# On-chip broadcast of the first two heads' forget sums for layer 1's attention, and a new order for the first two expert pairs in the MoE

A Trainium2 kernel in raw Bass, reviewed for correctness before it was run.

## The reference

~~~python
import jax, jax.numpy as jnp
from jax import lax
import numpy as np
D_MODEL = 1024
BATCH = 1
SEQ = 256
DEPTH = 2
N_META = 16
N_A_LAYERS = DEPTH // 2
N_B_LAYERS = DEPTH - N_A_LAYERS
M_HEADS = 4
M_DV = D_MODEL // M_HEADS
M_DK = M_DV // 2
M_CHUNK = 64
GATE_CAP = 15.0
M_PROJ = 2 * M_HEADS * M_DK + 2 * D_MODEL + 2 * M_HEADS
F_HEADS = 16
F_HD = D_MODEL // F_HEADS
Q_BLOCK = 128
N_GROUPS = 4
EXP_PER_GROUP = 4
N_EXPERTS = N_GROUPS * EXP_PER_GROUP
TOP_K_IN_GROUP = 2
D_EXPERT = D_MODEL // 4
EPS = 1e-6
NEG = -1e30
kernel_name = "mlstm_fox_yoco_hmoe_trunk"
def rmsnorm(x, g):
    xf = x.astype(jnp.float32)
    y = xf * lax.rsqrt(jnp.mean(xf * xf, axis=-1, keepdims=True) + EPS)
    return (y * g.astype(jnp.float32)).astype(x.dtype)
def _heads(t, n, d):
    b, l = t.shape[:2]
    return t.reshape(b, l, n, d).transpose(0, 2, 1, 3)
def mlstm_mixer(h, w_in, b_gate, g_out, w_out):
    B, L, _ = h.shape
    f32 = jnp.float32
    qk_w = M_HEADS * M_DK
    proj = h @ w_in
    q, k, v, o, gates = jnp.split(proj, [qk_w, 2 * qk_w, 2 * qk_w + D_MODEL, 2 * qk_w + 2 * D_MODEL], axis=-1)
    gates = gates.astype(f32) + b_gate.astype(f32)
    gates = GATE_CAP * jnp.tanh(gates / GATE_CAP)
    i_pre = gates[..., :M_HEADS].transpose(0, 2, 1)
    log_f = jax.nn.log_sigmoid(gates[..., M_HEADS:]).transpose(0, 2, 1)
    pad = M_CHUNK - N_META
    def pad_seq(t, val=0.0):
        return jnp.pad(t, [(0, 0), (0, 0), (pad, 0)] + [(0, 0)] * (t.ndim - 3), constant_values=val)
    q = pad_seq(_heads(q, M_HEADS, M_DK).astype(f32) * (M_DK ** -0.5))
    k = pad_seq(_heads(k, M_HEADS, M_DK).astype(f32))
    v = pad_seq(_heads(v, M_HEADS, M_DV).astype(f32))
    li = pad_seq(i_pre, NEG)
    lf = pad_seq(log_f, 0.0)
    Lp = L + pad
    NC = Lp // M_CHUNK
    def chunk(t):
        return t.reshape(t.shape[:2] + (NC, M_CHUNK) + t.shape[3:])
    q, k, v, li, lf = chunk(q), chunk(k), chunk(v), chunk(li), chunk(lf)
    b = jnp.cumsum(lf, axis=-1)
    g_tot = b[..., -1]
    a = g_tot[..., None] - b + li
    m_loc = jnp.max(a, axis=-1)
    wts = jnp.exp(a - m_loc[..., None])
    kv_loc = jnp.einsum('bhncd,bhnce->bhnde', k * wts[..., None], v)
    n_loc = jnp.einsum('bhncd,bhnc->bhnd', k, wts)
    def step(carry, inp):
        c_prev, n_prev, m_prev = carry
        g, m_l, kv_l, n_l = inp
        m_new = jnp.maximum(g + m_prev, m_l)
        s_old = jnp.exp(g + m_prev - m_new)
        s_loc = jnp.exp(m_l - m_new)
        c_new = s_old[..., None, None] * c_prev + s_loc[..., None, None] * kv_l
        n_new = s_old[..., None] * n_prev + s_loc[..., None] * n_l
        return (c_new, n_new, m_new), (c_prev, n_prev, m_prev)
    init = (jnp.zeros((B, M_HEADS, M_DK, M_DV), f32), jnp.zeros((B, M_HEADS, M_DK), f32),
            jnp.zeros((B, M_HEADS), f32))
    mv = lambda t: jnp.moveaxis(t, 2, 0)
    _, (c_st, n_st, m_st) = lax.scan(step, init, (mv(g_tot), mv(m_loc), mv(kv_loc), mv(n_loc)))
    c_st = jnp.moveaxis(c_st, 0, 2)
    n_st = jnp.moveaxis(n_st, 0, 2)
    m_st = jnp.moveaxis(m_st, 0, 2)
    causal = jnp.tril(jnp.ones((M_CHUNK, M_CHUNK), bool))
    dmat = jnp.where(causal, b[..., :, None] - b[..., None, :] + li[..., None, :], NEG)
    bq = b + m_st[..., None]
    m_t = jnp.maximum(jnp.max(dmat, axis=-1), bq)
    s_mat = jnp.einsum('bhncd,bhnsd->bhncs', q, k) * jnp.exp(dmat - m_t[..., None])
    inter = jnp.exp(bq - m_t)
    num = (jnp.einsum('bhncs,bhnse->bhnce', s_mat, v)
           + inter[..., None] * jnp.einsum('bhncd,bhnde->bhnce', q, c_st))
    den = s_mat.sum(-1) + inter * jnp.einsum('bhncd,bhnd->bhnc', q, n_st)
    hout = num / jnp.maximum(jnp.abs(den), jnp.exp(-m_t))[..., None]
    hout = hout.reshape(B, M_HEADS, Lp, M_DV)[:, :, pad:].transpose(0, 2, 1, 3)
    hout = rmsnorm(hout.astype(h.dtype), g_out)
    hout = hout * jax.nn.sigmoid(o.astype(f32)).astype(h.dtype).reshape(B, L, M_HEADS, M_DV)
    return hout.reshape(B, L, D_MODEL) @ w_out
def shared_kv(s, g_kv, w_kv, b_fg, g_k):
    h = rmsnorm(s, g_kv)
    k, v, f_pre = jnp.split(h @ w_kv, [D_MODEL, 2 * D_MODEL], axis=-1)
    k = rmsnorm(_heads(k, F_HEADS, F_HD), g_k)
    v = _heads(v, F_HEADS, F_HD)
    log_f = jax.nn.log_sigmoid(f_pre.astype(jnp.float32) + b_fg.astype(jnp.float32))
    F = jnp.cumsum(log_f, axis=1).transpose(0, 2, 1)
    return k, v, F
def fox_mixer(h, w_q, g_q, w_o, k, v, F):
    B, S, _ = h.shape
    L = k.shape[2]
    q = rmsnorm(_heads(h @ w_q, F_HEADS, F_HD), g_q) * (F_HD ** -0.5)
    nb = S // Q_BLOCK
    qb = q.reshape(B, F_HEADS, nb, Q_BLOCK, F_HD).transpose(2, 0, 1, 3, 4)
    fqb = F[:, :, N_META:].reshape(B, F_HEADS, nb, Q_BLOCK).transpose(2, 0, 1, 3)
    qpos = (N_META + jnp.arange(S, dtype=jnp.int32)).reshape(nb, Q_BLOCK)
    kpos = jnp.arange(L, dtype=jnp.int32)
    def block(args):
        qi, fi, pi = args
        s = (jnp.einsum('bhqd,bhkd->bhqk', qi, k).astype(jnp.float32)
             + fi[..., None] - F[:, :, None, :])
        s = jnp.where(kpos[None, :] <= pi[:, None], s, NEG)
        p = jax.nn.softmax(s, axis=-1).astype(v.dtype)
        return jnp.einsum('bhqk,bhkd->bhqd', p, v)
    o = lax.map(block, (qb, fqb, qpos))
    o = o.transpose(1, 0, 3, 2, 4).reshape(B, S, D_MODEL)
    return o @ w_o
def hier_moe(h, w_group, b_group, w_router, b_router, w_gate, w_up, w_down):
    shp = h.shape
    x = h.reshape(-1, D_MODEL)
    T = x.shape[0]
    f32 = jnp.float32
    gl = (x @ w_group).astype(f32) + b_group.astype(f32)
    top_g = jnp.argmax(gl, axis=-1)
    p_g = jnp.take_along_axis(jax.nn.softmax(gl, axis=-1), top_g[:, None], axis=-1)
    el = ((x @ w_router).astype(f32) + b_router.astype(f32)).reshape(T, N_GROUPS, EXP_PER_GROUP)
    el_g = jnp.take_along_axis(el, top_g[:, None, None], axis=1)[:, 0]
    top_v, top_i = lax.top_k(el_g, TOP_K_IN_GROUP)
    p_e = jax.nn.softmax(top_v, axis=-1) * p_g
    eidx = top_g[:, None] * EXP_PER_GROUP + top_i
    gates = (jax.nn.one_hot(eidx, N_EXPERTS, dtype=f32) * p_e[..., None]).sum(1).astype(x.dtype)
    y = jnp.zeros_like(x)
    for grp in range(N_GROUPS):
        sl = slice(grp * EXP_PER_GROUP, (grp + 1) * EXP_PER_GROUP)
        hg = jnp.einsum('td,edf->tef', x, w_gate[sl])
        hu = jnp.einsum('td,edf->tef', x, w_up[sl])
        act = jax.nn.silu(hg) * hu * gates[:, sl, None]
        y = y + jnp.einsum('tef,efd->td', act, w_down[sl])
    return y.reshape(shp)
def setup_inputs(seed: int = 0) -> dict:
    key = jax.random.key(seed)
    ks = jax.random.split(key, 24)
    f32 = jnp.float32
    def nrm(k, shape, fan):
        return jax.random.normal(k, shape, f32) * (fan ** -0.5)
    def gain(k, shape):
        return 1.0 + 0.02 * jax.random.normal(k, shape, f32)
    NA, NB = N_A_LAYERS, N_B_LAYERS
    kb1, kb2 = jax.random.split(ks[4])
    m_b_gate = jnp.concatenate([
        -2.0 + 0.5 * jax.random.normal(kb1, (NA, M_HEADS), f32),
        jax.random.uniform(kb2, (NA, M_HEADS), f32, 3.0, 6.0)], axis=-1)
    return {
        "x": jax.random.normal(ks[0], (BATCH, SEQ, D_MODEL), f32),
        "meta_tokens": jax.random.normal(ks[1], (N_META, D_MODEL), f32),
        "norm_mix": gain(ks[2], (DEPTH, D_MODEL)),
        "norm_ffn": gain(ks[3], (DEPTH, D_MODEL)),
        "m_w_in": nrm(ks[5], (NA, D_MODEL, M_PROJ), D_MODEL),
        "m_b_gate": m_b_gate,
        "m_g_out": gain(ks[6], (NA, M_HEADS, M_DV)),
        "m_w_out": nrm(ks[7], (NA, D_MODEL, D_MODEL), D_MODEL),
        "kv_norm": gain(ks[8], (D_MODEL,)),
        "kv_w": nrm(ks[9], (D_MODEL, 2 * D_MODEL + F_HEADS), D_MODEL),
        "kv_b_f": jax.random.uniform(ks[10], (F_HEADS,), f32, 1.0, 6.0),
        "k_norm": gain(ks[11], (F_HD,)),
        "f_w_q": nrm(ks[12], (NB, D_MODEL, D_MODEL), D_MODEL),
        "f_q_norm": gain(ks[13], (NB, F_HD)),
        "f_w_o": nrm(ks[14], (NB, D_MODEL, D_MODEL), D_MODEL),
        "moe_w_group": nrm(ks[15], (DEPTH, D_MODEL, N_GROUPS), D_MODEL),
        "moe_b_group": 0.01 * jax.random.normal(ks[16], (DEPTH, N_GROUPS), f32),
        "moe_w_router": nrm(ks[17], (DEPTH, D_MODEL, N_EXPERTS), D_MODEL),
        "moe_b_router": 0.01 * jax.random.normal(ks[18], (DEPTH, N_EXPERTS), f32),
        "moe_w_gate": nrm(ks[19], (DEPTH, N_EXPERTS, D_MODEL, D_EXPERT), D_MODEL),
        "moe_w_up": nrm(ks[20], (DEPTH, N_EXPERTS, D_MODEL, D_EXPERT), D_MODEL),
        "moe_w_down": nrm(ks[21], (DEPTH, N_EXPERTS, D_EXPERT, D_MODEL), D_EXPERT),
    }
def reference(x, meta_tokens, norm_mix, norm_ffn, m_w_in, m_b_gate, m_g_out, m_w_out,
              kv_norm, kv_w, kv_b_f, k_norm, f_w_q, f_q_norm, f_w_o,
              moe_w_group, moe_b_group, moe_w_router, moe_b_router,
              moe_w_gate, moe_w_up, moe_w_down):
    B = x.shape[0]
    meta = jnp.broadcast_to(meta_tokens[None].astype(x.dtype), (B, N_META, D_MODEL))
    h = jnp.concatenate([meta, x], axis=1)
    k_sh = v_sh = F_sh = None
    for l in range(DEPTH):
        if l < N_A_LAYERS:
            h = h + mlstm_mixer(rmsnorm(h, norm_mix[l]), m_w_in[l], m_b_gate[l], m_g_out[l], m_w_out[l])
        else:
            if l == N_A_LAYERS:
                k_sh, v_sh, F_sh = shared_kv(h, kv_norm, kv_w, kv_b_f, k_norm)
                h = h[:, N_META:]
            j = l - N_A_LAYERS
            h = h + fox_mixer(rmsnorm(h, norm_mix[l]), f_w_q[j], f_q_norm[j], f_w_o[j], k_sh, v_sh, F_sh)
        h = h + hier_moe(rmsnorm(h, norm_ffn[l]), moe_w_group[l], moe_b_group[l], moe_w_router[l],
                         moe_b_router[l], moe_w_gate[l], moe_w_up[l], moe_w_down[l])
    return h
_drawn_inputs = setup_inputs
def setup_inputs(seed=0):
    import zlib
    import numpy as np
    out = dict(_drawn_inputs(seed))
    spreads = {}
    factors = {'kv_norm': 5.565, 'k_norm': 4.201, 'f_q_norm': 7.382}
    for name, (base, spread) in spreads.items():
        noise = np.random.default_rng([zlib.crc32(name.encode()), seed]).standard_normal(out[name].shape)
        drawn = base * np.exp(spread * noise) if base else spread * noise
        out[name] = __import__('jax').numpy.asarray(drawn.astype(out[name].dtype))
    for name, factor in factors.items():
        out[name] = (out[name] * factor).astype(out[name].dtype)
    return out
~~~

## The kernel before

This version passed the check below.

Parts that the change does not touch are left out, as marked.

~~~python
import concourse.bass as bass
from concourse import mybir
from contextlib import ExitStack
F32 = mybir.dt.float32
BF16 = mybir.dt.bfloat16
I32 = mybir.dt.int32
ALU = mybir.AluOpType
ACT = mybir.ActivationFunctionType
AX = mybir.AxisListType
P = 128
D = 1024
KB = D // P
SEQ = 256
META = 16
NT = SEQ + META
EPS = 1e-6
NEG = -1e30
TILES = [(0, 128, META), (1, 128, META + 128), (2, META, 0)]
KTILES = [(0, 128, 0), (1, 128, 128), (2, META, 256)]
TILES0 = [(0, 128, META), (1, META, 0), (2, 128, META + 128)]
TILES1 = [(0, 128, META), (1, 128, META + 128)]
MH, MDK, MDV = 4, 128, 256
GATE_CAP = 15.0
FH, FHD = 16, 64
NE, NG, EPG = 16, 4, 4
FE = 256
CAP = 64
NPAIR = NE // 2
NSLOT = NE * CAP
HALF_CAP = CAP // 2
OVF_MAX = 15
HALF = D // 2
UC = 256
RING = 12
PU = 6
NXG = 3
NY = 3
LIVE = 2048.0
MIX0, MIX1, FFN0, FFN1, KVN, GOUT = 0, 8, 16, 24, 32, 40
def build(nc, io, out):
    ctx = ExitStack()
    with ctx:
        def sb(name, shape, dt=F32):
            return ctx.enter_context(nc.sbuf_tensor(name, shape, dt))
        sems = {}
        def sem(name):
            if name not in sems:
                sems[name] = ctx.enter_context(nc.semaphore(name))
# ... lines 49 to 57 left out
        sgoT = gate_area[:, 0:KB * NT].rearrange("p (j t) -> p j t", t=NT)
        cspB = gate_area[:, :].rearrange("p (h t) -> p h t", t=NT)
        WL, WL2 = 2 * NT - P, 3 * NT - 3 * P
        wflat = hxT[:, 2, :]
# ... lines 62 to 112 left out
        pair_ones = sb("pair_ones", [P, P])
        sel4 = sb("sel4", [32 + MH, MH, P])
        ones16 = sb("ones16", [P, NE])
        eps_col = sb("eps_col", [P, 1])
# ... lines 117 to 134 left out
        RW, RC = 33, 32
# ... lines 136 to 144 left out
        row_m = tok_flat[32:32 + MH, D + 2 * NT:D + 3 * NT]
        f_z, f_a, f_m, f_sp, f_csp, f_one = [tok_flat[0:FH, D + i * NT:D + (i + 1) * NT] for i in range(6)]
        oT = tok_flat[:, 0:KB * SEQ].rearrange("p (j q) -> p j q", q=SEQ)
        cspD = [tok_flat[:, 2 * D + i * 2 * (META + P):2 * D + (i + 1) * 2 * (META + P)]
# ... lines 149 to 162 left out
        RAW, FOLD, IDX = 288, 384, 496
        SPREAD = (5, 6, 7, 0)
# ... lines 165 to 193 left out
        bank = [ctx.enter_context(nc.psum_tensor(f"bank{i}", [P, 512], F32)) for i in range(8)]
        xs = [nc.dram_tensor(f"xs{l}", [n_, D], F32, kind="Internal").ap() for l, n_ in ((0, NT), (1, SEQ))]
        cs_dram = nc.dram_tensor("cs_dram", [FH, NT], F32, kind="Internal").ap()
        PH = {"q0": 4, "k0": 4, "v0": 8, "o0": 8, "out0": 8, "kqv1": 24, "out1": 8}
        PHASES = ["q0", "k0", "v0", "o0", "out0", "kqv1", "out1"]
        PROJ = ["q0", "k0", "v0", "o0", "kqv1"]
# ... lines 200 to 205 left out
        U_MOE = [U_FIRST["out0"] + 4, U_FIRST["out1"] + 4]
        w_in, kv_w = io["m_w_in"][0], io["kv_w"]
        SRC = {"q0": [(w_in, 0)], "k0": [(w_in, 512)], "v0": [(w_in, 1024)], "o0": [(w_in, 2048)],
# ... lines 209 to 218 left out
        BESIDE = [[u_ + 2 * PU, u_ + 2 * PU + 1, u_ + 2 * PU + 4] for u_ in U_MOE]
# ... lines 220 to 245 left out
        TR = ["vt0"]
        ORDER = {"proj": PROJ, "tr": TR}
# ... lines 248 to 297 left out
        UNITS = [(1, 0), (1, 1), (0, 0), (0, 1)]
        OP, OD = 7, 9
        block = ctx.enter_context(nc.Block())
        @block.sync
        def _(sp):
            def slot_is_free(s):
# ... lines 304 to 315 left out
                for ph in PROJ:
                    if U_FIRST[ph] <= old < U_FIRST[ph] + PH[ph] // 2:
                        last = max(c for c in range(PH[ph]) if unit_of(ph, c)[0] == old)
                        sp.wait_ge(*done("proj", ph, last + 1))
                for l in (0, 1):
# ... lines 321 to 323 left out
                    for b in range(NPAIR):
                        for par in (0, 1):
                            g, u_, d = expert_units(l, b, par)
                            if old in (g, u_):
                                sp.wait_ge(*in_layer("gu_done", l, max(b + 1, 2)))
                            if old == d:
                                sp.wait_ge(*in_layer("down_done", l, max(2 * b + 2, 4)))
            def load_units(ph):
                for i in range(PH[ph] // 2):
# ... lines 333 to 336 left out
                    if s == 0:
                        h0, h1 = slice(0, KB // 2), slice(KB // 2, KB)
                        src = w[:, c0:c0 + UC].rearrange("(k p) c -> p k c", k=KB)
                        sp.dma_start(unit(s)[:, h0, :], src[:, h0, :]).then_inc(sem("unit0_first"), 16)
                        sp.dma_start(unit(s)[:, h1, :], src[:, h1, :]).then_inc(arrived(s)[0], 16)
                        continue
                    sp.dma_start(unit(s), w[:, c0 + u_ * UC:c0 + (u_ + 1) * UC].rearrange("(k p) c -> p k c", k=KB)) \
                        .then_inc(arrived(s)[0], 16)
            def load_moe(l):
                def gate_up(b, pars=(0, 1)):
                    for par in pars:
                        for s, w in zip(expert_units(l, b, par), (io["moe_w_gate"], io["moe_w_up"])):
# ... lines 349 to 351 left out
                def down(b, pars=(0, 1)):
                    for par in pars:
                        s = expert_units(l, b, par)[2]
                        slot_is_free(s)
                        sp.dma_start(unit_flat(s),
                                     io["moe_w_down"][l, 2 * b + par, :, :].rearrange("(p f) d -> p (f d)", f=2)) \
                            .then_inc(arrived(s)[0], 16)
                gate_up(0)
                gate_up(1)
                if l == 0:
                    gate_up(2, (0,))
                down(0)
                down(1)
                if l == 1:
                    gate_up(2, (0,))
                down(2, (0,))
                for b in range(2, NPAIR):
                    gate_up(b, [par for par in (0, 1) if not beside(b, par)])
                    if b >= 3:
                        down(b - 1, [par for par in (0, 1) if not beside(b - 1, par)])
# ... lines 372 to 395 left out
            with nc.allow_non_contiguous_dma(reason="small parameter vectors"):
# ... lines 397 to 407 left out
                for l in (0, 1):
                    sp.dma_start(w_rt[:, l, :, 0:NG], io["moe_w_group"][l].rearrange("(k p) c -> p k c", k=KB)) \
                        .then_inc(sem("small2_loaded"), 16)
                    sp.dma_start(w_rt[:, l, :, NG:NG + NE], io["moe_w_router"][l].rearrange("(k p) c -> p k c", k=KB)) \
                        .then_inc(sem("small2_loaded"), 16)
                    sp.dma_start(b_rt[:, l, 0:NG], io["moe_b_group"][l].partition_broadcast(P)) \
                        .then_inc(sem("small2_loaded"), 16)
                    sp.dma_start(b_rt[:, l, NG:NG + NE], io["moe_b_router"][l].partition_broadcast(P)) \
                        .then_inc(sem("small2_loaded"), 16)
            for ph in PHASES[3:5]:
# ... lines 418 to 432 left out
        def _(pool):
# ... lines 434 to 450 left out
            const(pool.memset(negsel[:, :, :], 0.0))
            const(pool.memset(sel4[0:MH, :, :], 0.0))
            const(pool.memset(pair_ones[:, :], 1.0))
            const(pool.memset(onesb[:, :], 1.0))
# ... lines 455 to 460 left out
            const(pool.affine_select(out=mask_st[:, :], in_=mask_st[:, :], compare_op=ALU.is_ge, fill=NEG, base=0,
                                     pattern=[[1, NT]], channel_multiplier=-1))
            const(pool.affine_select(out=sel4[0:MH, :, :], in_=sel4[0:MH, :, :], compare_op=ALU.not_equal, fill=1.0,
                                     base=0, pattern=[[-1, MH], [0, P]], channel_multiplier=1))
            const(pool.affine_select(out=pair_ones[:, 0:64], in_=pair_ones[:, 0:64], compare_op=ALU.is_ge, fill=0.0,
# ... lines 466 to 528 left out
                        pool.wait_ge(*in_layer("tx_done", l, 2 * (b - NXG) + 2))
                    pool.indirect_dma_start(
                        out=xg[b % NXG], out_offset=None, in_=xs[l],
                        in_offset=bass.IndirectOffsetOnAxis(ap=idx[:, b:b + 1], axis=0)) \
                        .then_inc(sem(f"x_in{b % NXG}"), 16)
                pool.wait_ge(*in_layer("ktot_ready", l, 1))
                k_n = pool.value_load(tbl[0:1, 0:1], min_val=0, max_val=OVF_MAX)
                with pool.If(k_n > 0):
                    with pool.Fori(1, OVF_MAX + 1) as k:
                        with pool.If(k_n >= k):
                            pool.wait_ge(sem(f"ov_dve{l}"), OD * k - (OD - 2))
                            alone(pool)
                            pool.indirect_dma_start(
                                out=xg[0][0:CAP, :], out_offset=None, in_=xs[l],
                                in_offset=bass.IndirectOffsetOnAxis(ap=oidx[0:CAP, 0:1], axis=0)) \
                                .then_inc(sem(f"ox_in{l}"), 16)
                            pool.wait_ge(sem(f"ov_dve{l}"), OD * k)
                            alone(pool)
            moe(0)
            pool.wait_ge(sem("csp1_ready"), 1)
            pool.dma_start(cs_dram, f_csp).then_inc(sem("cs_out"), 16)
            pool.wait_ge(sem("cs_out"), 16)
            for i in range(4):
                pool.dma_start(cspB[:, 4 * i:4 * i + 4, :], cs_dram[4 * i:4 * i + 4, :].partition_broadcast(P)) \
                    .then_inc(sem(f"cspB_ready{i}"), 16)
            for a in range(1, KB):
                pool.wait_ge(sem(f"cspB_ready{a // 2}"), 16)
                if a >= 3:
                    pool.wait_ge(sem("score_ready"), 4 * (a - 1))
                heads = cspB[:, 2 * a:2 * a + 2, :]
                wide = [P, 2, META + P]
                pool.tensor_tensor(heads[:, :, META + P:NT], heads[:, :, META + P:NT],
                                   mask_w[:, META:META + P].unsqueeze(1).to_broadcast([P, 2, P]), ALU.add) \
                    .then_inc(sem("csp_masked"), 1)
                pool.tensor_tensor(cspD[a % 2], heads[:, :, 0:META + P],
                                   mask_w[:, :].unsqueeze(1).to_broadcast(wide), ALU.add).then_inc(sem("csp_masked"), 1)
                pool.wait_ge(sem("csp_masked"), 2 * a)
            moe(1)
        @block.scalar
        def _(act):
            chain = [0]
            def link(ins):
                chain[0] += 1
                ins.then_inc(sem("act_chain"), 1)
                act.wait_ge(sem("act_chain"), chain[0])
            def load_exp_ln():
                act.preload_act_table_set("natural_log_exp_and_others")
# ... lines 576 to 590 left out
            for k in range(KB):
                act.wait_ge(sem("hT_in"), k + 1)
                act.activation(sgoT[:, k, :], hT[:, k, :], ACT.Copy, scale=gT[:, MIX0 + k:MIX0 + k + 1]) \
                    .then_inc(sem("xT_norm0"), 1)
            for k in range(KB):
                act.activation(xT[:, k, :], hT[:, k, :], ACT.Square).then_inc(sem("sq_norm0"), 1)
            act.wait_ge(sem("ssq_norm0"), KB)
            act.activation(rsB[64:65, :], bank[4][64:65, 0:NT], ACT.Copy).then_inc(sem("rs_norm0"), 1)
            act.wait_ge(sem("srow_mm"), 1)
            link(act.activation(rsB[:, :], bank[5][:, 0:NT], ACT.Ln, bias=eps_col[:, :], scale=1.0 / D))
# ... lines 601 to 606 left out
            def keys(j):
                act.wait_ge(*done("proj", "k0", j + 1))
                act.activation(kT[:, j, :], bank[j % 2][:, 0:NT], ACT.Copy).then_inc(sem(f"proj_read{j % 2}"), 1)
            keys(0)
            act.wait_ge(sem("gate_rows_dve"), 2)
# ... lines 612 to 622 left out
            for j in range(8):
                act.wait_ge(*done("tr", "vt0", j + 1))
                src = bank[2 + j % 2][:, 0:384].rearrange("p (t c) -> p t c", t=3)
                c = slice(j * P, (j + 1) * P)
                act.activation(v0[:, 0:2, c], src[:, 0:2, :], ACT.Copy)
                act.activation(v0[0:META, 2, c], src[0:META, 2, :], ACT.Copy) \
                    .then_inc(sem(f"tr_read{j % 2}"), 1)
            def out_gate(j):
# ... lines 631 to 654 left out
            def moe(l):
# ... lines 656 to 663 left out
                def part_rows(p):
                    c0, w = part_cols(l, p)
                    act.wait_ge(*in_layer("logits_mm", l, p + 1))
                    act.activation(lgT[:, c0 - off:c0 - off + w], bank[4 + p][:, 0:w], ACT.Copy).then_inc(sem("lgT_ready"), 1)
                    act.wait_ge(*in_layer("lg_tr", l, p + 1))
                    ts = part_tiles(l, p)
# ... lines 670 to 674 left out
                    for t, rows, _ in ts:
                        act.wait_ge(*in_layer("xr_tr", l, 2 * t + 2))
                        home = rows_home(l, t).rearrange("p (q c) -> p q c", q=KB)
                        for half in (0, 1):
                            b = bank[(0 if l == 0 and t == 1 else 6) + half]
                            ins = act.activation(home[0:rows, :, half * P // 2:(half + 1) * P // 2],
                                                 b[0:rows, :].rearrange("p (c q) -> p q c", q=KB), ACT.Copy,
                                                 scale=rs[0:rows, t:t + 1])
                        ins.then_inc(sem("rows_made"), 1)
                    if l == 1:
                        for half in (0, 1):
                            ins = act.activation(h_tok[:, p, half * HALF:(half + 1) * HALF], bank[6 + half][:, :], ACT.Copy)
                        ins.then_inc(sem("h_tok_ready"), 1)
                        act.wait_ge(sem("h_tok_ready"), p + 1)
# ... lines 689 to 691 left out
                def rows_spread():
                    for r in range(4):
                        act.wait_ge(*in_layer("bc_mm", l, r + 1))
                        act.activation(bc4[:, r, 0:n], bank[SPREAD[r]][:, 0:n], ACT.Copy).then_inc(sem("bc_ready"), 1)
                def xgT_evac(b):
                    act.wait_ge(*in_layer("tx_done", l, 2 * b + 2))
                    if b >= 2:
                        act.wait_ge(*in_layer("gu_done", l, b - 1))
                    for q in range(4, KB):
                        ins = act.activation(xgT[b % 2][:, q, :], bank[0][:, (q - 4) * P:(q - 3) * P], ACT.Copy,
                                             scale=gains_x[:, l, q:q + 1])
                    ins.then_inc(sem("xT_read"), 1)
                def silu(b):
                    act.wait_ge(*in_layer("gu_done", l, b + 1))
                    if b >= 2:
                        act.wait_ge(*in_layer("act_ready", l, b - 1))
                    act.activation(sg[b % 2], bank[1][:, 0:FE], ACT.Silu).then_inc(sem("silu_done"), 1)
                def y_evac(b):
                    act.wait_ge(*in_layer("down_done", l, 2 * b + 2))
                    if b >= NY:
                        act.wait_ge(*in_layer("c_done", l, all_combined(l, b - NY)))
                    if b == 0:
                        act.wait_ge(*in_layer("xs_written", l, 16 * nt))
                    if b == 1:
                        act.wait_ge(*in_layer("idx_ready", l, 2))
                    act.activation(ybuf(b)[:, HALF:D], bank[3][:, :], ACT.Copy).then_inc(sem("y_read1"), 1)
                for g in range(len(out_groups(l, 0))):
                    square(0, g)
                part_rows(0)
                square(1, 0)
                xgT_evac(0)
                square(1, 1)
                part_rows(1)
                act.wait_ge(*in_layer("soft_in", l, 1))
                act.activation(t4b[:, 0:nt, :], t4[:, 0:nt, :], ACT.Exp).then_inc(sem("soft_exp"), 1)
                act.wait_ge(*in_layer("soft_in", l, 2))
                act.activation(ex[:, 0:nt, :], dv[:, 0:nt, :], ACT.Exp).then_inc(sem("soft_exp"), 1)
                act.preload_act_table(ACT.Silu)
                silu(0)
                xgT_evac(1)
                y_evac(0)
                silu(1)
                rows_spread()
                xgT_evac(2)
                y_evac(1)
                silu(2)
                xgT_evac(3)
                for b in range(3, NPAIR):
                    silu(b)
                    y_evac(b - 1)
                    if b + 1 < NPAIR:
                        xgT_evac(b + 1)
                y_evac(NPAIR - 1)
                act.wait_ge(*in_layer("ktot_ready", l, 1))
                k_n = act.value_load(tbl[0:1, 0:1], min_val=0, max_val=OVF_MAX)
                with act.If(k_n > 0):
                    with act.Fori(1, OVF_MAX + 1) as k:
                        with act.If(k_n >= k):
                            act.wait_ge(sem(f"ov_pe{l}"), OP * k - (OP - 3))
                            act.activation(sg[0][0:CAP, :], bank[1][0:CAP, 0:FE], ACT.Silu).then_inc(sem(f"ov_act{l}"), 1)
                            act.wait_ge(sem(f"ov_dve{l}"), OD * k)
                            alone(act)
            moe(0)
            for k in range(KB):
                act.wait_ge(sem("hadd0"), combined(0, NPAIR - 1, k // 2, 1))
                act.activation(xT[:, k, :], hT[:, k, :], ACT.Copy, scale=gT[:, KVN + k:KVN + k + 1]) \
                    .then_inc(sem("xT_norm1"), 1)
            for k in range(KB // 2):
# ... lines 760 to 768 left out
            act.wait_ge(sem("ssq_norm1"), KB)
            act.activation(rsB[:, :], bank[3][:, 0:NT], ACT.Copy).then_inc(sem("rs_norm1"), 1)
            act.wait_ge(sem("xqT_ready"), KB + 1)
            link(act.activation(rsB[:, :], bank[5][:, 0:NT], ACT.Ln, bias=eps_col[:, :], scale=1.0 / D))
# ... lines 773 to 778 left out
            for j in range(KB + 1):
                a = j - 1
                if 1 <= j < KB:
                    head_square(0, "kT", j, NT)
                if a >= 0:
                    for u, (qt, hh) in enumerate(UNITS):
                        nk = META + P * (qt + 1)
                        act.wait_ge(sem("score_ready"), 4 * a + u + 1)
                        act.activation(pr[qt][:, hh, 0:nk], pr[qt][:, hh, 0:nk], ACT.Exp, scale=-1.0,
                                       bias=nmax[:, a, u:u + 1], accum_out=sums[:, a, u:u + 1]) \
                            .then_inc(sem("prob_ready"), 1)
                if j < KB:
                    head_rstd(0, "kT", j, NT)
                    head_square(1, "qT", j, SEQ)
                    if j == 0:
                        act.wait_ge(sem("gate_rows_dve"), 3)
                        link(act.activation(f_a, f_a, ACT.Exp, scale=-1.0))
                        act.activation(f_a, f_a, ACT.Ln, bias=1.0).then_inc(sem("gate_rows_act"), 1)
                if a >= 0:
                    act.wait_ge(sem("ptB_done"), a + 1)
                    if a >= 1:
                        act.wait_ge(sem("pv_done"), a)
                    act.activation(ptB, bank[7][:, 0:256].rearrange("p (h q) -> p h q", h=2), ACT.Copy)
                    act.activation(ptM, bank[7][0:2 * META, 256:512], ACT.Copy).then_inc(sem("ptB_read"), 1)
                if j < KB:
                    head_rstd(1, "qT", j, SEQ)
                    act.wait_ge(sem("vt_done"), j + 1)
                    act.activation(v1[:, :, j * P:(j + 1) * P], bank[3][:, 0:2 * P].rearrange("p (t c) -> p t c", t=2),
                                   ACT.Copy)
                    act.activation(vm[:, j, :], bank[3][0:2 * META, 2 * P:3 * P], ACT.Copy).then_inc(sem("vt_read"), 1)
            moe(1)
            act.wait_ge(sem("result_ready"), 2)
            act.dma_start(out[0, 1 * P:2 * P, 0 * HALF:1 * HALF], h_tok[:, 1, 0 * HALF:1 * HALF]) \
                .then_inc(sem("out_written"), 16)
            act.wait_ge(sem("result_ready"), 4)
            act.dma_start(out[0, 1 * P:2 * P, 1 * HALF:2 * HALF], h_tok[:, 1, 1 * HALF:2 * HALF]) \
                .then_inc(sem("out_written"), 16)
        @block.vector
        def _(dve):
            chain = [0]
            def link(ins):
                chain[0] += 1
                ins.then_inc(sem("dve_chain"), 1)
                dve.wait_ge(sem("dve_chain"), chain[0])
            dve.memset(ones_f[:, :], 1.0)
            dve.memset(eps_col[:, :], EPS)
            dve.memset(tok4[:, :, :], 0.0)
            dve.memset(wflat[:, 0:512], 1.0)
            dve.memset(w_rt[:, :, :, NG + NE:RC], 0.0)
            dve.memset(ones16[:, :], 1.0).then_inc(sem("init_ready"), 1)
# ... lines 829 to 841 left out
            link(dve.tensor_copy(negsel2, negsel))
            link(dve.tensor_copy(sel4[32:32 + MH, :, :], sel4[0:MH, :, :]))
            dve.wait_ge(sem("rs_norm0"), 2)
            queries(0)
# ... lines 846 to 865 left out
            link(dve.tensor_tensor(row_c, row_g[:, 0:NT], row_csp, ALU.add))
            link(dve.tensor_tensor_scan(row_M, row_c, row_c, -3.0e38, ALU.max, ALU.max))
            dve.tensor_tensor(row_m, row_M, row_csp, ALU.subtract).then_inc(sem("rows_ready"), 1)
            dve.wait_ge(sem("cm_mm"), 1)
# ... lines 870 to 917 left out
            for hd in range(MH):
                dve.wait_ge(sem("head_sq"), hd + 1)
                dve.tensor_tensor(colT[0][:, :], colT[0][:, :], colT[1][:, :], ALU.add).then_inc(sem("head_sq2"), 1)
                link(dve.tensor_tensor(dsqB, dsqB, emB[:, hd, :], ALU.max))
                if hd + 1 < MH:
                    head_weights(hd + 1)
# ... lines 924 to 976 left out
            def moe(l):
# ... lines 978 to 989 left out
                def soft_groups():
                    link(dve.tensor_reduce(gmn, gl, AX.X, ALU.max))
                    dve.tensor_tensor(t4n, gl, gmn.to_broadcast([P, nt, 4]), ALU.subtract).then_inc(sem("soft_in"), 1)
                def soft_experts():
# ... lines 994 to 1035 left out
                def combine_weights(b):
# ... lines 1037 to 1044 left out
                    dve.sem_inc(sem("comb_ready"), 1)
                def act_mul(b):
                    if b >= 2:
                        dve.wait_ge(*in_layer("at_done", l, b - 1))
# ... lines 1049 to 1077 left out
                def counts():
                    dve.tensor_copy(posc[:, 0:nt * NE], bank[4][:, RAW:RAW + nt * NE])
                    link(dve.tensor_scalar(over[:, :, :], bank[4][:, RAW + nt * NE:RAW + (nt + 2) * NE]
                                           .rearrange("p (t e) -> p t e", t=2), -float(HALF_CAP), 0.0, ALU.add, ALU.max))
                    link(dve.scalar_tensor_tensor(nov[:, :], over[:, 0, :], float(CAP), over[:, 1, :], ALU.add, ALU.add))
                    link(dve.tensor_tensor(nov4[:, :, :], nov[:, :].unsqueeze(2).to_broadcast([P, NE, 4]),
                                           lim4[:, :].unsqueeze(1).to_broadcast([P, NE, 4]), ALU.is_gt))
                for g in range(len(out_groups(l, 0))):
                    add_out(l, 0, g)
                route_part(l, 0)
                first_rows(l, 0)
                x_evac(0)
                add_out(l, 1, 0)
                add_out(l, 1, 1)
                route_part(l, 1)
                chosen()
                soft_groups()
                soft_experts()
                first_rows(l, 1)
                act_mul(0)
                x_evac(1)
                actT_evac(0)
                slots_of_tokens()
                one_hot(256, 256)
                row_of_slot(l, 2, 4, 1)
                weights_of_tokens()
                y_evac(0)
                act_mul(1)
                dve.wait_ge(*in_layer("row4_mm", l, 1))
                dve.tensor_copy(row4[:, 0:n], bank[5][0:32 + MH, 0:n]).then_inc(sem("row4_ready"), 1)
                actT_evac(1)
                one_hot(0, 512)
                one_hot(256, 768)
                x_evac(2)
                row_of_slot(l, 4, 8, 2)
                y_evac(1)
                counts()
                combine_weights(0)
                combine_weights(1)
                further_rounds()
                for b in range(2, NPAIR):
                    combine_weights(b)
                    act_mul(b)
                    if b >= 3:
                        y_evac(b - 1)
                    if b + 1 < NPAIR:
                        x_evac(b + 1)
                    actT_evac(b)
                    if l == 0:
                        if b == 2:
                            add_combined(0)
# ... lines 1129 to 1232 left out
            def forget_rows():
# ... lines 1234 to 1237 left out
                link(dve.scalar_tensor_tensor(f_z, f_z, b_f[:, :], f_a, ALU.add, ALU.add))
                dve.scalar_tensor_tensor(f_a, f_z, -1.0, f_z, ALU.mult, ALU.max).then_inc(sem("gate_rows_dve"), 1)
                dve.tensor_scalar(f_m, f_z, 0.0, None, ALU.min)
            def forget_sums():
# ... lines 1242 to 1244 left out
                dve.wait_ge(sem("gate_rows_act"), 3)
                link(dve.tensor_tensor(f_sp, f_a, f_m, ALU.subtract))
                dve.tensor_tensor_scan(f_csp, f_one, f_sp, 0.0, ALU.mult, ALU.add).then_inc(sem("csp1_ready"), 1)
            dve.tensor_scalar(gq[:, :], gq[:, :], FHD ** -0.5, None, ALU.mult)
            def head_var(kind, name, j, n):
                c0 = NT - n
                dve.wait_ge(sem(f"{name}_ssq"), j + 1)
                if j == 0:
                    dve.wait_ge(sem("xqT_ready"), KB + 1)
                dve.scalar_tensor_tensor(sqb[kind][:, 0:n], bank[2][:, 0:n], 1.0 / FHD, epsB[:, c0:NT], ALU.mult, ALU.add) \
                    .then_inc(sem(f"{name}_var"), 1)
            def head_scaled(kind, name, dst, g, j, n):
                c = 3 * j + kind
                dve.wait_ge(sem(f"{name}_rstd"), j + 1)
                ins = dve.scalar_tensor_tensor(dst[:, j, 0:n], bank[c % 2][:, 0:n], g[:, :], sqb[kind][:, 0:n],
                                               ALU.mult, ALU.mult)
                link(ins)
                dve.sem_inc(sem(f"{name}_ready"), 1)
                dve.sem_inc(sem(f"proj_read{c % 2}"), 1)
            for j in range(KB + 1):
                a = j - 1
                if a >= 0:
                    if a == 0:
                        dve.wait_ge(sem("cspB_ready0"), 16)
                    else:
                        dve.wait_ge(sem("ptB_done"), a)
                        dve.wait_ge(sem("csp_masked"), 2 * a)
                    for u, (qt, hh) in enumerate(UNITS):
                        nk = META + P * (qt + 1)
                        dve.wait_ge(sem("qk_done"), 4 * a + u + 1)
                        dve.tensor_tensor_reduce(out=pr[qt][:, hh, 0:nk], in0=bank[4 + u][:, 0:nk],
                                                 in1=cspB[:, 2 * a + hh, 0:nk] if qt or a == 0 else cspD[a % 2][:, hh, :], scale=-1.0, scalar=3.0e38, op0=ALU.add,
                                                 op1=ALU.min, accum_out=nmax[:, a, u:u + 1]) \
                            .then_inc(sem("score_ready"), 1)
                if j < KB:
                    head_var(0, "kT", j, NT)
                if a >= 0:
                    dve.wait_ge(sem("prob_ready"), 4 * a + 4)
                    link(dve.reciprocal(rsums[:, a, :], sums[:, a, :]))
                    for u, (qt, hh) in enumerate(UNITS):
                        nk = META + P * (qt + 1)
                        ins = dve.tensor_scalar(pr[qt][:, hh, 0:nk], pr[qt][:, hh, 0:nk], rsums[:, a, u:u + 1], None,
                                                ALU.mult)
                    ins.then_inc(sem("pr_ready"), 1)
                if j == 0:
                    forget_rows()
                if j < KB:
# ... lines 1292 to 1324 left out
        def _(pe):
# ... lines 1326 to 1474 left out
            def moe(l):
# ... lines 1476 to 1525 left out
                def out_second():
                    pe.wait_ge(sem("consts_made"), 3)
                    for j in range(KB):
                        for k in range(KB):
# ... lines 1530 to 1552 left out
                            out_block(l, 1, j, k, k + 1)
                def tokens_to_rows():
                    pe.wait_ge(*in_layer("tok4_ready", l, 1))
                    for t, rows, c0 in tiles:
# ... lines 1557 to 1560 left out
                def spread_rows():
                    pe.wait_ge(*in_layer("row4_ready", l, 1))
                    pe.wait_ge(*in_layer("xr_read", l, 2))
                    for r in range(4):
                        g = slice(32 * (r % 2), 32 * (r % 2) + MH)
                        pe.matmul(bank[SPREAD[r]][:, 0:n], sel4[g, r, :], row4[g, 0:n], start=True, stop=True,
                                  skip_group_check=True).then_inc(sem("bc_mm"), 1)
                def rows_picked(p, half):
# ... lines 1569 to 1584 left out
                def rows_to_cols(b, half):
# ... lines 1586 to 1595 left out
                    ins.then_inc(sem("tx_done"), 1)
                def gate_up(b):
                    pe.wait_ge(*in_layer("xT_read0", l, b + 1))
                    if b >= 1:
# ... lines 1600 to 1658 left out
                            break
                        if l == 0 and (i >= 2 or b >= 2):
                            before_b, before_i = (b, i - 2) if i >= 2 else (b - 1, i + 2)
                            pe.wait_ge(sem("hadd0"), combined(0, before_b, before_i, parts[-1]))
                        for c in ((0, 1) if l == 0 else (0,)):
                            for part in parts:
                                s = slice(0, P) if b < 2 else slice(CAP * part, CAP * (part + 1))
                                c0, w = part_cols(l, part)
                                if l == 0:
                                    j = 2 * i + c
                                    ins = pe.matmul(bank[4 + part + 2 * (i % 2)][:, c * w:(c + 1) * w], y[s, j * P:(j + 1) * P],
                                                    comb[s, b, c0:c0 + w], start=True, stop=True, skip_group_check=True)
                                else:
                                    ins = pe.matmul(bank[4 + 2 * part + half][:, :], comb[s, b, c0 - off:c0 - off + w],
                                                    y[s, half * HALF:(half + 1) * HALF], start=(b == part),
                                                    stop=(b == NPAIR - 1), skip_group_check=True)
                                if l == 1 or c == 1:
                                    ins.then_inc(sem("c_done"), 1)
                out_second()
                gate_up(0)
                rows_picked(1, 0)
                act_tr(0)
                rows_picked(1, 1)
                down(0, 0)
                down(0, 1)
                gate_up(1)
                tokens_to_rows()
                act_tr(1)
                spread_rows()
                down(1, 0)
                down(1, 1)
                rows_to_cols(2, 0)
                rows_of_slots(5, (4, 5, 6, 7))
                rows_to_cols(2, 1)
                gate_up(2)
                rows_to_cols(3, 0)
                act_tr(2)
                combine(0, 0)
                rows_to_cols(3, 1)
                combine(0, 1)
                combine(1, 0)
                combine(1, 1)
                for b in range(3, NPAIR):
                    gate_up(b)
                    down(b - 1, 0)
                    down(b - 1, 1)
                    if b + 1 < NPAIR:
                        rows_to_cols(b + 1, 0)
                    act_tr(b)
                    combine(b - 1, 0)
# ... lines 1709 to 1783 left out
                        else:
                            pe.wait_ge(sem("sq2_norm1"), k + 1 - KB // 2)
                    for k in (k0, k0 + 1):
                        r = 2 * RC * (k % 2)
                        ins = pe.matmul(bank[3][r:r + FH, 0:NT], w_f[:, k, :], xT[:, k, :], start=(k < 2),
                                        stop=(k >= KB - 2), skip_group_check=True)
                        if k == KB - 1:
                            ins.then_inc(sem("f_mm"), 1)
                        pe.matmul(bank[3][r + RC:r + 2 * RC, 0:NT], ones_f[:, 0:RC], qT[:, k, :], start=(k < 2),
                                  stop=(k >= KB - 2), skip_group_check=True).then_inc(sem("ssq_norm1"), 1)
            def head_ssq(kind, name, j, n):
                pe.wait_ge(sem(f"{name}_sq"), j + 1)
                if kind == 1:
                    pe.wait_ge(sem("kT_var"), j + 1)
                elif j >= 1:
                    pe.wait_ge(sem("qT_var"), j)
                pe.matmul(bank[2][:, 0:n], pair_ones[:, :], sqb[kind][:, 0:n], start=True, stop=True) \
                    .then_inc(sem(f"{name}_ssq"), 1)
            def scores(a):
                pe.wait_ge(sem("kT_ready"), a + 1)
                pe.wait_ge(sem("qT_ready"), a + 1)
                if a >= 1:
                    pe.wait_ge(sem("o_read"), a)
                for u0 in (0, 2):
                    for u in (u0, u0 + 1):
                        qt, hh = UNITS[u]
                        nk = META + P * (qt + 1)
                        ph = slice(64 * hh, 64 * hh + 64)
                        ins = pe.matmul(bank[4 + u][:, 0:nk], qT[ph, a, qt * P:(qt + 1) * P], kT[ph, a, 0:nk], start=True,
                                        stop=True)
                        if a > 0:
                            ins.then_inc(sem("qk_done"), 1)
                    for u in (u0, u0 + 1) if a == 0 else ():
                        nk = META + P * (UNITS[u][0] + 1)
                        pe.matmul(bank[4 + u][:, nk - P:nk], identb[:, :], mask_ts[:, :], start=False, stop=True,
                                  skip_group_check=True).then_inc(sem("qk_done"), 1)
            def probs_tr(a):
                pe.wait_ge(sem("pr_ready"), a + 1)
                for hh in (0, 1):
                    for qt in (0, 1):
                        c = 256 * hh + P * qt
                        ins = pe.transpose(bank[6][:, c:c + P], pr[qt][:, hh, META:META + P], ident[:, :])
                ins.then_inc(sem("ptA_done"), 1)
                for hh in (0, 1):
                    pe.transpose(bank[7][:, P * hh:P * hh + P], pr[1][:, hh, META + P:NT], ident[:, :])
                for qt in (0, 1):
                    ins = pe.transpose(bank[7][0:2 * META, 256 + P * qt:256 + P * qt + P], prw[qt][:, 0:2 * META],
# ... lines 1831 to 1844 left out
            for j in range(KB + 1):
# ... lines 1846 to 1848 left out
                    forget_and_squares()
                    pe.wait_ge(sem("xqT_ready"), KB)
                    project("kqv1", 1, xqT, SEQ, k1=3)
                    pe.wait_ge(sem("rs_norm1"), 1)
                    pe.matmul(bank[5][:, 0:NT], ssel[:, :], rsB[:, :], start=True, stop=True).then_inc(sem("srow_mm"), 1)
                    head_ssq(0, "kT", 0, NT)
                    project("kqv1", 1, xqT, SEQ, k0=3)
                elif j < KB:
                    project("kqv1", 3 * j, xT, NT)
                if a >= 0:
                    scores(a)
                if 1 <= j < KB:
                    head_ssq(0, "kT", j, NT)
                    project("kqv1", 3 * j + 1, xqT, SEQ)
                elif j == KB:
                    pe.wait_ge(*read("proj", "kqv1", 0, 12))
                    for jo in range(4):
                        out_block(1, 0, jo, 0, KB - 1)
                if a >= 0:
                    probs_tr(a)
                if j < KB:
                    head_ssq(1, "qT", j, SEQ)
                    project("kqv1", 3 * j + 2, xT, NT)
                else:
                    pe.wait_ge(*read("proj", "kqv1", 1, 12))
                    for jo in (4, 5):
                        out_block(1, 0, jo, 0, KB - 1)
                if a >= 0:
                    values(a)
                if j < KB:
                    pe.wait_ge(*read("proj", "kqv1", (3 * j + 2) % 2, (3 * j + 2) // 2 + 1))
                    if j >= 1:
                        pe.wait_ge(sem("vt_read"), j)
                    else:
                        pe.wait_ge(sem("gate_rows_dve"), 3)
                    for t in (0, 1):
                        pe.transpose(bank[3][:, t * P:(t + 1) * P], colT[j % 2][:, META + P * t:META + P * t + P],
                                     ident[:, :])
                    pe.transpose(bank[3][0:2 * META, 2 * P:3 * P], vmT[j % 2], ident[:, :]).then_inc(sem("vt_done"), 1)
            for j in (6, 7):
                out_block(1, 0, j, 0, KB - 1)
            pe.wait_ge(sem("o_read"), KB)
            for j in range(KB):
                out_block(1, 0, j, KB - 1, KB)
            moe(1)
_INS = ["x", "meta_tokens", "norm_mix", "norm_ffn", "m_w_in", "m_b_gate", "m_g_out", "m_w_out", "kv_norm", "kv_w",
        "kv_b_f", "k_norm", "f_w_q", "f_q_norm", "f_w_o", "moe_w_group", "moe_b_group", "moe_w_router",
        "moe_b_router", "moe_w_gate", "moe_w_up", "moe_w_down"]
def kernel(**inputs):
# ... lines 1898 to 1902 left out
    for name in _INS:
        a = np.ascontiguousarray(inputs[name])
        arrays["in_" + name] = a
        io[name] = nc.dram_tensor("in_" + name, a.shape, mybir.dt.from_np(a.dtype), kind="ExternalInput").ap()
    out = nc.dram_tensor("out_0", (1, SEQ, D), F32, kind="ExternalOutput").ap()
# ... lines 1908 to 1911 left out
~~~

## The change

The first attention step of layer 1 no longer waits for its forget sums to go out to DRAM and return broadcast. The tensor engine copies heads 0 and 1 of `f_csp` to all partitions with one-hot `sel4` matmuls into banks 6 and 7, and the scalar engine moves them into `cspB`; the DMA now brings only heads 2 to 15. In the MoE, `gate_up(1)`, `silu(1)` and `act_mul(1)` move ahead of the down projection and evacuation of pair 0. The first pairs then run in the order that the steady-state loop already uses, and the tensor engine waits less.

~~~diff
--- before.py
+++ after.py
@@ -548,9 +548,10 @@
             pool.wait_ge(sem("csp1_ready"), 1)
             pool.dma_start(cs_dram, f_csp).then_inc(sem("cs_out"), 16)
             pool.wait_ge(sem("cs_out"), 16)
             for i in range(4):
-                pool.dma_start(cspB[:, 4 * i:4 * i + 4, :], cs_dram[4 * i:4 * i + 4, :].partition_broadcast(P)) \
+                h0 = max(4 * i, 2)
+                pool.dma_start(cspB[:, h0:4 * i + 4, :], cs_dram[h0:4 * i + 4, :].partition_broadcast(P)) \
                     .then_inc(sem(f"cspB_ready{i}"), 16)
             for a in range(1, KB):
                 pool.wait_ge(sem(f"cspB_ready{a // 2}"), 16)
                 if a >= 3:
@@ -728,10 +729,10 @@
                 act.activation(ex[:, 0:nt, :], dv[:, 0:nt, :], ACT.Exp).then_inc(sem("soft_exp"), 1)
                 act.preload_act_table(ACT.Silu)
                 silu(0)
                 xgT_evac(1)
+                silu(1)
                 y_evac(0)
-                silu(1)
                 rows_spread()
                 xgT_evac(2)
                 y_evac(1)
                 silu(2)
@@ -801,8 +802,12 @@
                     act.activation(ptB, bank[7][:, 0:256].rearrange("p (h q) -> p h q", h=2), ACT.Copy)
                     act.activation(ptM, bank[7][0:2 * META, 256:512], ACT.Copy).then_inc(sem("ptB_read"), 1)
                 if j < KB:
                     head_rstd(1, "qT", j, SEQ)
+                    if j == 0:
+                        for h in (0, 1):
+                            act.wait_ge(sem("csp_bc"), h + 1)
+                            act.activation(cspB[:, h, :], bank[6 + h][:, 0:NT], ACT.Copy).then_inc(sem("csp_first"), 1)
                     act.wait_ge(sem("vt_done"), j + 1)
                     act.activation(v1[:, :, j * P:(j + 1) * P], bank[3][:, 0:2 * P].rearrange("p (t c) -> p t c", t=2),
                                    ACT.Copy)
                     act.activation(vm[:, j, :], bank[3][0:2 * META, 2 * P:3 * P], ACT.Copy).then_inc(sem("vt_read"), 1)
@@ -1100,10 +1105,10 @@
                 slots_of_tokens()
                 one_hot(256, 256)
                 row_of_slot(l, 2, 4, 1)
                 weights_of_tokens()
+                act_mul(1)
                 y_evac(0)
-                act_mul(1)
                 dve.wait_ge(*in_layer("row4_mm", l, 1))
                 dve.tensor_copy(row4[:, 0:n], bank[5][0:32 + MH, 0:n]).then_inc(sem("row4_ready"), 1)
                 actT_evac(1)
                 one_hot(0, 512)
@@ -1264,9 +1269,9 @@
             for j in range(KB + 1):
                 a = j - 1
                 if a >= 0:
                     if a == 0:
-                        dve.wait_ge(sem("cspB_ready0"), 16)
+                        dve.wait_ge(sem("csp_first"), 2)
                     else:
                         dve.wait_ge(sem("ptB_done"), a)
                         dve.wait_ge(sem("csp_masked"), 2 * a)
                     for u, (qt, hh) in enumerate(UNITS):
@@ -1678,12 +1683,12 @@
                 gate_up(0)
                 rows_picked(1, 0)
                 act_tr(0)
                 rows_picked(1, 1)
+                gate_up(1)
                 down(0, 0)
+                tokens_to_rows()
                 down(0, 1)
-                gate_up(1)
-                tokens_to_rows()
                 act_tr(1)
                 spread_rows()
                 down(1, 0)
                 down(1, 1)
@@ -1803,8 +1808,10 @@
                 pe.wait_ge(sem("kT_ready"), a + 1)
                 pe.wait_ge(sem("qT_ready"), a + 1)
                 if a >= 1:
                     pe.wait_ge(sem("o_read"), a)
+                else:
+                    pe.wait_ge(sem("csp_first"), 2)
                 for u0 in (0, 2):
                     for u in (u0, u0 + 1):
                         qt, hh = UNITS[u]
                         nk = META + P * (qt + 1)
@@ -1868,8 +1875,13 @@
                     probs_tr(a)
                 if j < KB:
                     head_ssq(1, "qT", j, SEQ)
                     project("kqv1", 3 * j + 2, xT, NT)
+                    if j == 0:
+                        pe.wait_ge(sem("csp1_ready"), 1)
+                        for h in (0, 1):
+                            pe.matmul(bank[6 + h][:, 0:NT], sel4[0:MH, h, :], f_csp[0:MH, :], start=True, stop=True) \
+                                .then_inc(sem("csp_bc"), 1)
                 else:
                     pe.wait_ge(*read("proj", "kqv1", 1, 12))
                     for jo in (4, 5):
                         out_block(1, 0, jo, 0, KB - 1)
~~~

## The check

The check is the build for the chip, then a run in the instruction-level simulator with its race detector on. The run must end, and the outputs must be finite and agree with the reference within bounds. The ways it can end:

A. it passes
B. a data race: two accesses to the same memory (SBUF, PSUM or DRAM) that nothing orders, a PSUM bank conflict among them
C. a semaphore race: a wait that different increments can meet, or an increment or clear that is not ordered with a wait and can change what the wait sees
D. deadlock or hang: instructions wait on each other for ever, whether the build finds the cycle, the simulator stops, or the run times out
E. NaN or inf turns up in an output or on the way
F. wrong values: finite, but they differ from the reference by more than the check allows
G. a read of memory that was never written or still holds another tile's data, or an access out of bounds
H. the build refuses the kernel: no space, an operand or instruction that the hardware rules do not allow, or a check of the builder such as low-precision accumulation
I. the chip stops the program with an error

## The review, before the run

**MoE order.** The PE now runs `gate_up(1)`, `down(0,0)`, `tokens_to_rows()`, `down(0,1)`, `act_tr(1)`.
- `gate_up(1)` needs `x_evac(1)` on DVE and, presumably, `xgT_evac(1)` and `act_mul(0)`. All three come earlier in their own streams.
- `silu(1)` needs `gu_done` 2 and no longer stands behind ACT's `y_evac(0)`. `act_mul(1)` follows it.
- The loop from b = 3 already has `gate_up(b)`, then `down(b - 1, ...)`, with `silu(b)` and `act_mul(b)` before `y_evac(b - 1)`.
- Pairs 0 and 1 need 12 units, the whole `RING`, so their loads do not appear to wait on each other.
- `tokens_to_rows` waits for `tok4_ready`. That would form a cycle only if a hidden part of `down(0,1)` feeds `row_of_slot(l, 2, 4, 1)`. This is a small deadlock risk.
- `sg[1]` and the act buffer are now written before `y_evac(0)`'s `xs_written` wait. That matters only if hidden aliases overlap the row buffers.

**Broadcast, shapes and values.** `sel4[0:MH, h, :]` is one where partition equals h. With K = 4 and `f_csp[0:MH, :]`, bank `6 + h` receives head h on 128 partitions and 272 columns, which fits one bank. The operands are finite fp32.

**Banks 6 and 7.** Layer 0's combine reads finish before `xT_norm1`, through ACT's `hadd0` waits, and the projections depend on that. ACT reads the new contents after `csp_bc` 1 and 2. `scores(0)` writes banks 4 to 7 again only after `pe.wait_ge(sem("csp_first"), 2)`. This is safe.

**`cspB`.** ACT writes heads 0 and 1, and DVE waits for `csp_first` 2. With `h0 = max(4 * i, 2)` the DMAs cover 2:4, 4:8, 8:12 and 12:16, disjoint from ACT's part. Pool masks heads from 2 upward, and DVE at a ≥ 1 waits for `csp_masked` 2a. Counts match.

**Deadlock at j = 0.** The PE waits for `csp1_ready` after issuing project 0, 1 and 2 and both `head_ssq`. DVE's forget sums need ACT's `gate_rows_act`, which precedes ACT's `csp_bc` wait. No cycle is visible.

**`f_csp` as a matmul operand: least trust.** `f_csp` is a view of `tok_flat` and now has a second reader. It is item 4 of `tok_flat[0:FH, D + i * NT:...]`, so its columns are 1024 + 4·272 = 2112 up to 2384.

`cspD` lies in the same tensor from `2 * D`, 288 columns each. `cspD[0]` is 2048 to 2336 and `cspD[1]` is 2336 to 2624. Together they cover all of `f_csp`.

Pool writes `cspD[a % 2]` on all 128 partitions. At a = 1 it overwrites `f_csp` columns 2336 to 2384, and at a = 2 columns 2112 to 2336. Before the change `f_csp`'s only visible reader after the scan was Pool's DMA to `cs_dram`, and `pool.wait_ge(sem("cs_out"), 16)` protected that read.

The PE now reads partitions 0 to 3 of the same bytes. For a = 1 and a = 2 Pool waits only for `cspB_ready0`, `cspB_ready1` and its own `csp_masked`. The wait on `score_ready` begins at `if a >= 3`. Nothing in Pool's stream waits for `csp_bc`, `csp_first` or anything after them.

Both sides start from `csp1_ready` and then run independently. In time the PE should win, because Pool first makes two DMA trips at about 2 µs of fixed cost each (the Trainium skill, "DMA: Bandwidth & Descriptors"). The values would then be right. That is luck of timing and not an order, and a race detector working on semaphores should report the matmul's read against Pool's write. A Pool wait for `csp_bc` 2 before the first `cspD` write would close it.

Chances: A 16, B 68, C 2, D 6, E 1, F 3, G 2, H 1, I 1.

Forecast: B.

## The result

The version failed with a data race.

~~~text
RaceCondition: Single-core race (core 0)
WRITE(tok) without proper synchronization with prior op READ(tok) which is PE instruction #1080, but this WRITE is only synchronized with PE instructions through #1069.
Prior Instruction I-4542 :  PE Matmult out=[dt.float32@bank7_set:[[512, 128], [1, 272]]] in=[dt.float32@tok_set+2112:[[3072, 4], [1, 272]], dt.float32@sel4_set+128:[[512, 4], [1, 128]]] start_tensor_calc=True stop_tensor_calc=True tile_size=(32, 128) tile_position=(0, 0)  update:S[csp_bc]++1
Current Instruction I-589 :  PL TensorTensor out=[dt.float32@tok_set+2336:[[3072, 128], [1, 288]]] in=[dt.float32@gate_area_set+544:[[4352, 128], [272, 2], [1, 144]], dt.float32@mask_w_set:[[144, 128], [0, 2], [1, 144]]] op=AluOpType.add  update:S[csp_masked]++1
~~~

## The repair

A later version passed the same check. Against the failing version:

~~~diff
--- before.py
+++ after.py
@@ -548,18 +548,20 @@
             pool.wait_ge(sem("csp1_ready"), 1)
             pool.dma_start(cs_dram, f_csp).then_inc(sem("cs_out"), 16)
             pool.wait_ge(sem("cs_out"), 16)
             for i in range(4):
                 h0 = max(4 * i, 2)
                 pool.dma_start(cspB[:, h0:4 * i + 4, :], cs_dram[h0:4 * i + 4, :].partition_broadcast(P)) \
                     .then_inc(sem(f"cspB_ready{i}"), 16)
             for a in range(1, KB):
                 pool.wait_ge(sem(f"cspB_ready{a // 2}"), 16)
+                if a == 1:
+                    pool.wait_ge(sem("csp_first"), 2)
                 if a >= 3:
                     pool.wait_ge(sem("score_ready"), 4 * (a - 1))
                 heads = cspB[:, 2 * a:2 * a + 2, :]
                 wide = [P, 2, META + P]
                 pool.tensor_tensor(heads[:, :, META + P:NT], heads[:, :, META + P:NT],
                                    mask_w[:, META:META + P].unsqueeze(1).to_broadcast([P, 2, P]), ALU.add) \
                     .then_inc(sem("csp_masked"), 1)
                 pool.tensor_tensor(cspD[a % 2], heads[:, :, 0:META + P],
                                    mask_w[:, :].unsqueeze(1).to_broadcast(wide), ALU.add).then_inc(sem("csp_masked"), 1)
~~~

## Why

**The fault.** The change gives `f_csp` a second reader and leaves its next overwriter without an order against that reader. The new reader is the PE: `pe.matmul(bank[6 + h][:, 0:NT], sel4[0:MH, h, :], f_csp[0:MH, :], start=True, stop=True)`. The overwriter is Pool: `pool.tensor_tensor(cspD[a % 2], heads[:, :, 0:META + P], ...)`.

**The arithmetic.** `f_csp` and `cspD` are both views of `tok_flat`.
- `f_csp` is item 4 of `tok_flat[0:FH, D + i * NT:D + (i + 1) * NT]`, so it takes columns 1024 + 4·272 = 2112 up to 2384.
- `cspD[0]` takes columns 2048 to 2336 and `cspD[1]` takes 2336 to 2624, on 128 partitions.

The message prints these numbers. The read is `tok_set+2112:[[3072, 4], [1, 272]]` and the write is `tok_set+2336:[[3072, 128], [1, 288]]`. They share partitions 0 to 3 and columns 2336 to 2384.

**Which trips.** The write's input is `gate_area_set+544`, and 544 = 2·272, so it starts at head 2, which is `a == 1`. That agrees with `cspD[1]`. The read uses `sel4_set+128` and bank 7, so it is the matmul with `h` = 1. The matmul with `h` = 0 reads the same columns and had no later order either.

**The missing order.** Pool waits for `csp1_ready`, for `cs_out`, for `cspB_ready0`, and then writes. The PE also waits for `csp1_ready` and then issues its two matmuls. Nothing after that orders the matmuls against Pool's writes at `a == 1` and `a == 2`. What Pool has learnt of the PE ends at instruction #1069, while the matmul is #1080, as the message says. Pool's first wait on later attention work is `if a >= 3`.

In the earlier version, the only reader of `f_csp` visible after the scan was Pool's own DMA to `cs_dram`, which `pool.wait_ge(sem("cs_out"), 16)` covered. That wait says nothing of the PE.

**The repair.** The one change is `if a == 1:` with `pool.wait_ge(sem("csp_first"), 2)`. ACT adds to `csp_first` when its copy of bank `6 + h` completes, and it starts that copy only after `csp_bc` has reached `h + 1`. A count of 2 therefore means that both matmuls are complete. Pool passes the wait before its `cspD[1]` write, and the `cspD[0]` write at `a == 2` follows in Pool's own order. From `a == 3`, `score_ready` orders the rest.

This cures the fault: it adds the missing order and leaves data and layout alone. It brings no cycle, since the chain up to `csp_first` needs nothing that Pool gives after the wait, and DVE first needs `csp_masked` at `a == 1`.

The repair leaves the new MoE order, the narrowed DMAs, the `scores(0)` wait and the DVE wait on `csp_first` as they were. The later version passed with them, so they are not at fault. A wait for `csp_bc` 2 in the same place would order the same two accesses (not run).

**Not settled.** The message does not show whether the failing run read right values, nor which visible line instruction #1069 is. The message calls the read the prior operation; what it objects to is the missing order between the read and the write.

## On a chip

Harm is possible on a chip: if Pool's write came before or during the matmuls, some or all of the last 48 columns of the sums for heads 0 and 1 could be replaced by masked sums of another head. The Trainium skill's page "Trainium Architecture — The Big Picture" says that engines run independently and that unsynchronised access to the same memory is a real hazard; the overlap itself rests on the code and the message. How often it would happen is not shown: Pool first makes two DMA trips, which favours the PE, but nothing bounds how late the PE may come.

## The review in hindsight

The review chose the right letter and named the right pair of accesses. The step that decided it was to turn two views of `tok_flat` into column numbers: `f_csp` at 2112 to 2384 and `cspD[1]` at 2336 to 2624. The message prints the same offsets.

It then listed Pool's waits for the first trips and found that "Nothing in Pool's stream waits for `csp_bc`, `csp_first` or anything after them". It also kept likely timing apart from order: the PE would probably be first, and it still forecast a race. Its proposed wait for `csp_bc` 2 stands in the same place as the repair, which waits for `csp_first` 2 and so implies it.

The open doubts about the MoE order and its possible deadlock were closed by the later run. The quoted sentence is too wide as written, since from `a == 3` Pool does wait for `score_ready`, which comes after `csp_first`; it holds for the first two trips, where the race lies.

## What to carry to other kernels

When a change gives a buffer a new reader on another engine, find every later overwriter of its bytes, including writes through other views of the same tensor, and check that each is ordered after the new reader. Compute each view's columns and partitions as numbers, because different names hide the overlap. A wait that protected the old reader, here a DMA's completion, does not by itself cover the new one, and two engines released by the same semaphore are not thereby ordered against each other.
